# A change to a kernel

A Trainium2 kernel in raw Bass. Each change is traced through the code before it is run; then its result is given, and at the end why.

## The inputs

From the reference program:

~~~python
D_MODEL = 1024
BATCH = 1
SEQ = 512
DEPTH = 1
D_MIX = D_MODEL
HEAD_DIM = 64
D_ATTN = D_MIX // 2
N_HEADS = D_ATTN // HEAD_DIM
D_CONV = D_MIX - D_ATTN
D_IN = 3 * D_ATTN + 2 * D_CONV
CONV_WIDTH = 31
DILATED_BRANCHES = ((128, 1), (512, 4), (2048, 16))
ATTN_BLOCK = 128
N_GROUPS = 4
EXPERTS_PER_GROUP = 8
N_EXPERTS = N_GROUPS * EXPERTS_PER_GROUP
TOP_K_INNER = 2
D_EXPERT = D_MODEL // 2
MOE_BLOCK = 256
NORM_EPS = 1e-6
N_MOD = 6
CHUNK = 64
Q_BLOCK = 128
N_META = 16
SB_HEADS = 8
SB_HEAD_DIM = 64
GLA_HEADS = 4
GLA_HEAD_DK = 128
GLA_HEAD_DV = 256
GATE_RANK = 16
GATE_TAU = 16.0
D_FF = 2816
CONV_W = 3
N_BRANCHES = 2
EPS = 1e-6
SB_WIDTH = SB_HEADS * SB_HEAD_DIM
GLA_K_WIDTH = GLA_HEADS * GLA_HEAD_DK
GLA_V_WIDTH = GLA_HEADS * GLA_HEAD_DV
IN_WIDTHS = (SB_WIDTH, SB_WIDTH, SB_WIDTH, GLA_K_WIDTH, GLA_K_WIDTH, GLA_V_WIDTH, GLA_V_WIDTH, GATE_RANK, N_BRANCHES * D_MODEL)
_drawn_inputs = setup_inputs
def setup_inputs(seed=0):
    out = dict(first_inputs(seed))
    for name, value in second_inputs(seed + 1).items():
        if name != "x":
            out[name + "_2"] = value
    return out
def setup_inputs(seed=0):
    import zlib
    import numpy as np
    out = dict(_drawn_inputs(seed))
    spreads = {}
    factors = {'b_mod': 2.709,
     'g_norm1': 5.246,
     'conv_b': 8.0,
     'conv_ln_g': 7.401,
     'conv_ln_b': 7.242,
     'g_norm2': 3.135,
     'b_router_group': 8.0,
     'b_router_expert': 7.546,
     'gla_head_norm_2': 4.907,
     'norm_mix_post_2': 3.483,
     'norm_ffn_pre_2': 3.2,
     'conv_b_2': 5.098,
     'norm_ffn_post_2': 4.93}
    for name, (base, spread) in spreads.items():
        noise = np.random.default_rng([zlib.crc32(name.encode()), seed]).standard_normal(out[name].shape)
        drawn = base * np.exp(spread * noise) if base else spread * noise
        out[name] = __import__('jax').numpy.asarray(drawn.astype(out[name].dtype))
    for name, factor in factors.items():
        out[name] = (out[name] * factor).astype(out[name].dtype)
    return out
~~~

## The kernel

This version passes the check below. Parts that the changes do not touch are left out, as marked.

~~~python
import math
from contextlib import ExitStack
import concourse.bass as bass
from concourse import mybir
ALU = mybir.AluOpType
ACT = mybir.ActivationFunctionType
F32 = mybir.dt.float32
I32 = mybir.dt.int32
F32R = mybir.dt.float32r
U32 = mybir.dt.uint32
AX_X = mybir.AxisListType.X
P = 128
D = 1024
KT = D // P
SEQ = 512
TT = SEQ // P
META = 16
# ... lines 18 to 23 left out
HEADS, HD = 8, 64
# ... lines 25 to 27 left out
GROUPS, PER_GROUP, EXPERTS, FE = 4, 8, 32, 512
BR = 64
# ... lines 30 to 41 left out
class Steps:
    def __init__(self, eng, sem):
        self.eng, self.sem, self.n = eng, sem, 0
    def __call__(self, ins):
        self.n += 1
        ins.then_inc(self.sem, 1)
        self.eng.wait_ge(self.sem, self.n)
# ... lines 49 to 53 left out
def build_program(nc, a, out):
    ctx = ExitStack()
    with ctx:
        fixed = 24070
        fixed_mem = ctx.enter_context(nc.sbuf_tensor("fixed", [P, fixed], F32))
        psum = ctx.enter_context(nc.psum_tensor("psum", [P, 8, 512], F32))
# ... lines 60 to 62 left out
        place = [0]
# ... lines 64 to 71 left out
        before = region(P)
# ... lines 73 to 83 left out
            def sem(name):
                counter[0] += 1
                return cx.enter_context(nc.semaphore(name, num=counter[0] - 1))
# ... lines 87 to 90 left out
        high1, low1 = (ctx.enter_context(nc.semaphore(f"weights_{part}_parts")) for part in ("high", "low"))
        arrived2 = [ctx.enter_context(nc.semaphore(f"later_weights_arrived{i}")) for i in range(RAW_SLOTS)]
        high_ok, low_ok = (ctx.enter_context(nc.semaphore(f"later_weights_{part}_parts")) for part in ("high", "low"))
# ... lines 94 to 102 left out
        with nc.sbuf_tensor("first_block_memory", [P, 14576], F32) as arena:
# ... lines 104 to 114 left out
        parts_memory = ctx.enter_context(nc.sbuf_tensor("parts_memory", [P, tokens2 + weights2], F32R))
# ... lines 116 to 124 left out
        with nc.sbuf_tensor("linear_memory", [P, 14410], F32) as arena:
# ... lines 126 to 132 left out
        g["arena"] = ctx.enter_context(nc.sbuf_tensor("mix_memory", [P, 5960], F32))
# ... lines 134 to 190 left out
    step(dve.scalar_tensor_tensor(out=acc, in0=w[:, k, :], scalar=g["csil"][:, k:k + 1], in1=acc,
                                  op0=ALU.mult, op1=ALU.add))
# ... lines 193 to 205 left out
def input_projection(g):
    nc, a, psum, arena = g["nc"], g["a"], g["psum"], g["arena"]
# ... lines 208 to 240 left out
    with ExitStack() as cx:
        sem, dma_sem = g["semaphores"](cx)
# ... lines 243 to 337 left out
        def _(act):
# ... lines 339 to 345 left out
            def take(n):
                act.wait_ge(ready, n + 1)
                src, m = psum[:, n % 4 if n < 16 else 4 + n % 4, :], n % 4
                if n < 4:
                    act.activation(uT[:, m, TAPS - 1:TAPS - 1 + SEQ], src, ACT.Copy).then_inc(taken, 1)
                elif n < 8:
                    act.activation(y[:, m, :], src, ACT.Sigmoid).then_inc(taken, 1)
                elif n < 12:
                    act.activation(qT[:, m, :], src, ACT.Copy, scale=HD ** -0.5).then_inc(taken, 1)
                elif n < 16:
                    act.activation(kT[:, m, :], src, ACT.Copy).then_inc(taken, 1)
                else:
                    act.activation(v[:, m, :], src, ACT.Copy).then_inc(taken, 1)
            def spread_taps(s):
                steps = len(range(s, TAPS, SHIFTS))
                for c in range(P // GROUP):
                    act.activation(w4[GROUP * s:GROUP * s + GROUP, :, 0:steps, c],
                                   taps[GROUP * c:GROUP * c + GROUP, :, s::SHIFTS], ACT.Copy).then_inc(spread, 1)
# ... lines 364 to 384 left out
            act.activation(g["cols1"], psum[:, COLS_BANK, 0:N_COLS], ACT.Copy).then_inc(cols_sb, 1)
            act.activation(bias_cols, psum[:, COLS_BANK, N_COLS:N1], ACT.Copy).then_inc(cols_sb, 1)
            act.activation(g["convw"], psum[:, COLS_BANK, N1:N1 + N2], ACT.Copy).then_inc(cols_sb, 1)
            act.activation(g["convw2"], psum[:, COLS_BANK, N1 + N2:N1 + N2 + N3], ACT.Copy).then_inc(cols_sb, 1)
# ... lines 389 to 391 left out
            act.activation(mod_rows, psum[:, MOD_BANK, :], ACT.Copy).then_inc(rows_sb, 1)
# ... lines 393 to 404 left out
        def _(dve):
            step = Steps(dve, dve_step)
            def low_rows(k):
                dve.wait_ge(h_high, k + 1)
                dve.tensor_tensor(hTP[:, 1, k, :], htmp[:, k % 2, :], hTP[:, 0, k, :].bitcast(F32), ALU.subtract).then_inc(h_low, 1)
# ... lines 410 to 501 left out
        last = pe.transpose(g["psum"][:, 4 + k % 4, t * P:(t + 1) * P], g["xn"][:, t, k * P:(k + 1) * P], g["ident"])
    return last
def idle_products(g, pe, bank, count):
    for _ in range(count):
        pe.matmul(g["psum"][:, bank, :], g["ident"], g["constants"], start=True, stop=True)
def zero_stores(g, sp):
    table = g["dram"]["y"].rearrange("(b p) n -> p b n", p=P)
    per = BLOCKS * BR // P // ZERO_STORES
    def until(n):
        for i in range(g["zero_issued"][0], n):
            sp.dma_start(table[:, i * per:(i + 1) * per, :], g["meta"].unsqueeze(1).to_broadcast([P, per, D])).then_inc(
# ... lines 513 to 515 left out
def attention_and_conv(g):
    nc, a, psum, arena = g["nc"], g["a"], g["psum"], g["arena"]
# ... lines 518 to 533 left out
    PAIRS, STEPS = HEADS // 2, HEADS // 2 * TT
# ... lines 535 to 538 left out
    with ExitStack() as cx:
        sem, dma_sem = g["semaphores"](cx)
# ... lines 541 to 544 left out
        dstep = sem("attn_dve_step")
# ... lines 546 to 634 left out
        def _(act):
# ... lines 636 to 641 left out
            def take_probs(s):
# ... lines 643 to 645 left out
                for r in range(2):
                    act.wait_ge(pt_ps, 2 * s + r + 1)
                    act.activation(PT[pair % 2][:, r, 0:i + 1, i * P:(i + 1) * P],
                                   psum[:, T_BANK + r, 0:(i + 1) * P].rearrange("p (j n) -> p j n", j=i + 1), ACT.Copy).then_inc(pt_sb, 1)
# ... lines 650 to 652 left out
            def mod_rows(i):
# ... lines 654 to 661 left out
                act.activation(out, src, ACT.Copy).then_inc(rows_sb, 1)
# ... lines 663 to 683 left out
        def _(dve):
# ... lines 685 to 688 left out
            def diagonals(m):
# ... lines 690 to 692 left out
                dve.tensor_tensor(diag[:, m % 2, :, :], groups.unsqueeze(1).to_broadcast([P, TAP_STEPS * GROUPS_IN, GROUP]),
                                  w.to_broadcast([P, TAP_STEPS * GROUPS_IN, GROUP]), ALU.mult).then_inc(dg, 1)
            def scores(s):
# ... lines 696 to 705 left out
                for r in range(2):
                    u = 2 * s + r
                    dve.wait_ge(s_sb, u + 1)
                    dve.tensor_reduce(nmax[:, u:u + 1], sc[:, s % 3, r, 0:n], AX_X, ALU.max, negate=True).then_inc(mx, 1)
# ... lines 710 to 746 left out
def output_and_routing(g, sem, dma_sem):
    nc, a, psum, late, dram = g["nc"], g["a"], g["psum"], g["late"], g["dram"]
# ... lines 749 to 758 left out
    RL = EXPERTS_AT + EXPERTS
# ... lines 760 to 770 left out
    def room(n):
        used[0] += n
        assert used[0] <= 7184
        return late[:, used[0] - n:used[0]]
    def tiles(n):
        return room(TT * n).rearrange("p (t n) -> p t n", t=TT)
    wr = room(KT * RL).rearrange("p (k n) -> p k n", k=KT)
    rb = room(RL)
    logits, gmax, gidx, gexp = tiles(RL), tiles(8), tiles(8), tiles(4)
    gsum, ngm, chosen_group = room(TT), room(TT), room(TT)
    other, elog, emax, eidx = tiles(GROUPS), tiles(EXPERTS), tiles(8), tiles(8)
    chosen = tiles(2)
    gap, gap_exp, den = room(TT), room(TT), room(TT)
# ... lines 784 to 789 stand in the diff
    row_at, ended, expert_col, more_f = room(1), room(EXPERTS), room(1), room(1)[0:1, :]
    dest_early, dest_late = room(2 * TT), room(2 * TT)
    row_in, row_base, unused = room(1), room(FIRST_MORE), room(FIRST_MORE)
    counts, spot, sent, is_twin, is_spot, from_spot = (room(EXPERTS) for _ in range(6))
    most, most_at, twin, surplus = room(8), room(8), room(1), room(1)
    held = room(FIRST_MORE)
    g["used_rows"] = used_rows = small[:, 288:288 + FIRST_MORE].bitcast(I32)
    BIG = 1.5 * 2 ** 29
    ready, taken = sem("mix_in_psum"), sem("mix_taken")
    loads = dma_sem("router_loaded")
    ids_ok, wr_ok, eps_ok = sem("ids_built"), sem("router_pads"), sem("eps_ready")
    x1, ssq, root = sem("x1_ready"), sem("x1_squares"), sem("x1_root")
    h2s, h2_high, h2_low = sem("h2_ready"), sem("h2_high_parts"), sem("h2_low_parts")
    dstep = sem("routing_dve_step")
    t_ps, t_sb = sem("h2T_in_psum"), sem("h2T_ready")
    r_ps, both_ok, rank_ps = sem("logits_in_psum"), sem("choices_ready"), sem("ranks_in_psum")
    neg_ok, gexp_ok, gap_ok, gap_exp_ok = sem("max_negated"), sem("group_exp"), sem("gap_ready"), sem("gap_exp")
    vr, rt, z_ok, conv_out = sem("variance_ready"), sem("root_ready"), sem("conv_normed"), sem("swish_written")
    column_ok, row_ps = sem("expert_column"), sem("expert_row_in_psum")
    routed = sem("blocks_known")
    def route_sync(sp):
        sp.dma_start(g2, a["g_norm2"].to_broadcast([P, D])).then_inc(loads, 16)
        sp.dma_start(wr[:, :, 0:GROUPS], a["w_router_group"][0].rearrange("(p k) n -> p k n", p=P)).then_inc(loads, 16)
        sp.dma_start(wr[:, :, EXPERTS_AT:], a["w_router_expert"][0].rearrange("(p k) n -> p k n", p=P)).then_inc(loads, 16)
        sp.dma_start(rb[:, 0:GROUPS], a["b_router_group"].to_broadcast([P, GROUPS])).then_inc(loads, 16)
        sp.dma_start(rb[:, EXPERTS_AT:], a["b_router_expert"].to_broadcast([P, EXPERTS])).then_inc(loads, 16)
        load_expert(g, sp, 0)
        load_expert(g, sp, 1)
        for i, (sem, count) in enumerate(((ready, 2 * TT - 1), (ready, 2 * TT), (h2s, 2 * TT), (h2_low, TT), (r_ps, TT)), 2):
# ... lines 819 to 822 left out
    def route_pool(pool):
# ... lines 824 to 826 left out
        pool.iota(row_base.bitcast(I32), [[2 * BR, FIRST_MORE]], base=0, channel_multiplier=2).then_inc(ids_ok, 1)
        pool.iota(row_in.bitcast(I32), [[0, 1]], base=0, channel_multiplier=1).then_inc(ids_ok, 1)
        pool.iota(row_at.bitcast(I32), [[0, 1]], base=-BR, channel_multiplier=BR).then_inc(ids_ok, 1)
        pool.wait_ge(g["table_zeroed"], 16 * ZERO_STORES)
    def route_pe(pe):
# ... lines 832 to 874 left out
        idle_products(g, pe, 0, 4)
# ... lines 876 to 878 left out
        rows = lambda x: x.rearrange("p t n -> p (t n)")
        pe.matmul(psum[:, 7, 0:P], g["before"], rows(both), start=True, stop=False)
# ... lines 881 to 887 stand in the diff
    def route_act(act):
        act.wait_ge(vr, 1)
# ... lines 890 to 895 left out
        for t in range(TT):
# ... lines 897 to 900 left out
            for half in range(2):
                act.wait_ge(t_ps, 2 * t + half + 1)
                act.activation(h2T[:, 4 * half:4 * half + 4, t * P:(t + 1) * P],
                               psum[:, 4 + half, :].rearrange("p (k n) -> p k n", k=4), ACT.Copy).then_inc(t_sb, 1)
            act.activation(h2P[:, 0, t, :], h2[:, t, :], ACT.Copy).then_inc(h2_high, 1)
        act.wait_ge(neg_ok, 1)
        for t in range(TT):
            act.activation(gexp[:, t, :], logits[:, t, 0:GROUPS], ACT.Exp, bias=ngm[:, t:t + 1],
# ... lines 909 to 915 stand in the diff
            dve.wait_ge(ready, i + 1)
            cols = slice(512 * n, 512 * n + 512)
# ... lines 918 to 921 left out
            part = slice(64 * n, 64 * n + 64)
            h2_part = h2[:, t, :].rearrange("p (k n) -> p k n", k=KT)[:, :, part]
            step(dve.tensor_tensor(h2_part, strided(res[:, t, cols], KT), sc2.rearrange("p (k n) -> p k n", k=KT)[:, :, part],
                                   ALU.mult))
        def low_rows(t):
            dve.wait_ge(h2_high, t + 1)
            dve.tensor_tensor(h2P[:, 1, t, :], h2[:, t, :], h2P[:, 0, t, :].bitcast(F32), ALU.subtract).then_inc(h2_low, 1)
# ... lines 929 to 972 left out
        step(dve.scalar_tensor_tensor(out=sc2.rearrange("p (k n) -> p k n", k=KT), in0=sc2.rearrange("p (k n) -> p k n", k=KT),
                                      scalar=1.0, in1=strided(g2, KT), op0=ALU.add, op1=ALU.mult))
# ... lines 975 to 984 left out
        step(dve.tensor_scalar(row_base[BR:, :], row_base[BR:, :], 1.0 - 2 * BR, None, ALU.add))
        step(dve.tensor_scalar(row_in[BR:, :], row_in[BR:, :], -float(BR), None, ALU.add))
# ... lines 987 to 993 left out
            if t in (1, 2):
                low_rows(t - 1)
# ... lines 996 to 1003 stand in the diff
        step(dve.tensor_copy(twin, most_at[:, 0:1].bitcast(U32)))
        step(dve.tensor_scalar(twin, twin, float(FIXED - TWIN), None, ALU.add))
        step(dve.tensor_scalar(is_twin, from_spot, twin[:, 0:1], None, ALU.is_equal))
        step(dve.scalar_tensor_tensor(out=counted, in0=is_twin, scalar=-float(BR), in1=counts, op0=ALU.mult, op1=ALU.add))
        step(dve.tensor_scalar(counted, counted, 31.5 - BR, BIG, ALU.add, ALU.add))
# ... lines 1009 to 1011 left out
        step(dve.scalar_tensor_tensor(out=spot, in0=is_spot, scalar=twin[:, 0:1], in1=spot, op0=ALU.mult, op1=ALU.subtract))
        step(dve.tensor_tensor(spot, spot, iota[:, 0:EXPERTS], ALU.add))
        step(dve.scalar_tensor_tensor(out=sent, in0=spot, scalar=TWIN + 0.5, in1=spot, op0=ALU.is_ge, op1=ALU.add))
# ... lines 1015 to 1021 stand in the diff
        step(dve.scalar_tensor_tensor(out=where, in0=by_tile(sent), scalar=float(BR), in1=where, op0=ALU.mult, op1=ALU.add))
# ... lines 1023 to 1030 stand in the diff
        step(dve.scalar_tensor_tensor(out=counted, in0=is_spot, scalar=surplus[:, 0:1], in1=counted, op0=ALU.mult, op1=ALU.subtract))
        step(dve.tensor_copy(held[:, 0:TWIN + 1], counted[:, 0:TWIN + 1]))
        step(dve.tensor_scalar(held[:, TWIN + 1:TWIN + 2], most[:, 0:1], -float(BR), None, ALU.add))
        step(dve.tensor_copy(held[:, TWIN + 2:], counted[:, TWIN + 1:]))
        step(dve.tensor_scalar(unused, held, row_in[:, 0:1], float(2 ** 20), ALU.is_le, ALU.mult))
        step(dve.tensor_tensor(unused, unused, row_base, ALU.add))
# ... lines 1037 to 1044 stand in the diff
        step(dve.tensor_scalar(dest_late, dest_at, float(FIRST_MORE * BR - 1), None, ALU.max))
        step(dve.tensor_copy(dest.rearrange("p (t k) -> p k t", k=2), by_choice(dest_early)))
        step(dve.tensor_copy(dest_more.rearrange("p (t k) -> p k t", k=2), by_choice(dest_late)))
        step(dve.tensor_scalar(more_f, ends[0:1, EXPERTS:EXPERTS + 1], 1.0 / BR, None, ALU.mult))
        step(dve.tensor_copy(more[:, 0:1], more_f))
        dve.wait_ge(row_ps, 1)
        step(dve.tensor_scalar(expert_of, psum[0:1, 6, 0:MORE], float(EXPERTS - 1), None, ALU.min))
        dve.wait_ge(gexp_ok, TT)
        dve.wait_ge(gap_exp_ok, 1)
        step(dve.tensor_scalar(den, gap_exp, 1.0, None, ALU.add))
        step(dve.tensor_tensor(den, den, gsum, ALU.mult))
        wt = weight.rearrange("p (t k) -> p t k", k=2)
        step(dve.reciprocal(wt[:, :, 0], den))
        dve.tensor_tensor(wt[:, :, 1], wt[:, :, 0], gap_exp, ALU.mult).then_inc(routed, 1)
    return route_sync, route_pool, route_pe, last_route_pe, route_act, route_dve, routed
EXPERT_SLOTS = 7
BATCH = 4
BC = BATCH * BR
LOADS = 3 * EXPERTS
MORE_SLOTS = [0, 1, 4]
MORE_USES = [len(range(slot, LOADS, EXPERT_SLOTS)) for slot in MORE_SLOTS]
PAIRS = KT // 2
# ... lines 1067 to 1083 left out
def experts(g):
    nc, psum, dram, late, arena = g["nc"], g["psum"], g["dram"], g["late"], g["arena"]
    ident = g["ident"]
    g["expert_slots"] = slots = expert_slots(g)
    pick = g["parts_memory"][:, 0:TT * BC].rearrange("p (t n) -> p t n", t=TT)
    xT = arena[:, 1024:5120].rearrange("p (i k n) -> p i k n", i=2, k=KT)
# ... lines 1090 to 1095 left out
    BX, BG, BU, BH, BY = 0, 2, 3, 4, 5
# ... lines 1097 to 1112 left out
    with ExitStack() as cx:
        sem, dma_sem = g["semaphores"](cx)
        w_in = g["expert_arrived"]
        w_read, seen = sem("weights_read"), sem("stores_seen")
        pick_ok, picked_step, moved = sem("choice_ready"), sem("choice_step"), sem("places_moved")
        x_ps, xt_ok = sem("xT_in_psum"), sem("xT_ready")
        silu_ok, h_ok, h_seen, ht_ps, ht_ok = sem("silu_ready"), sem("hidden_ready"), sem("hidden_seen"), sem("hT_in_psum"), sem("hT_ready")
        y_sb, y_more, y_st = sem("y_ready"), dma_sem("y_more_stored"), [dma_sem(f"y_stored{i}") for i in range(Y_SLOTS)]
        used_ok, order_ok = sem("used_rows_known"), sem("order_known")
# ... lines 1122 to 1127 stand in the diff
        own_ok = sem("own_rows_chosen")
        own_pick = late[:, 5136:5648].rearrange("p (t i n) -> p t i n", t=TT, i=2)
# ... lines 1130 to 1135 left out
        def y_rows(b, h):
            return dram["y"].rearrange("(b r) n -> r b n", r=BR)[:, bass.ds(b, 1), 512 * h:512 * h + 512]
        def blocks_more(eng):
            eng.wait_ge(routed, 1)
# ... lines 1140 to 1167 left out
        def _(pool):
            def store(b, j):
                pool.wait_ge(y_sb, b + 1)
                pool.indirect_dma_start(
                    out=dram["y"].rearrange("r (h n) -> (r h) n", h=2),
                    out_offset=bass.IndirectOffsetOnAxis(ap=g["used_rows"][:, b:b + 1].bitcast(U32), axis=0),
                    in_=yb[j], in_offset=None, bounds_check=2 * BLOCKS * BR - 1, oob_is_err=False).then_inc(y_st[j], 16)
# ... lines 1175 to 1189 left out
        def _(pe):
            def select(s, u, part):
                bank = BX + u % 2
                if part == 0:
                    wait(pe, xt_ok, s - 1)
                for t in range(TT):
                    for i in range(2):
                        last = pe.matmul(psum[:, bank, part * BC:part * BC + BC], h2P[:, i, t, (2 * u + part) * P:(2 * u + part + 1) * P],
                                         pick[:, t, :], start=(t == 0 and i == 0), stop=(t == TT - 1 and i == 1))
                if part == 1:
                    last.then_inc(x_ps, 1)
# ... lines 1201 to 1207 stand in the diff
                w = slots[slot].rearrange("p (k n) -> p k n", k=KT)
                for k in range(KT):
# ... lines 1210 to 1213 left out
            def turn_h(b):
                pe.wait_ge(h_ok, b + 1)
                wait(pe, ht_ok, b)
                if not isinstance(b, int):
                    pe.nop().then_inc(h_seen, 1)
                for q in range(4):
                    for h in range(2):
                        last = pe.matmul(psum[half(h), BH, q * BR:(q + 1) * BR], hb[half(h), q * BR:(q + 1) * BR],
                                         ident[half(h), half(h)], start=True, stop=True)
                last.then_inc(ht_ps, 1)
            def down(b, slot, arrived):
# ... lines 1225 to 1228 left out
                for q in range(4):
                    for h in range(2):
                        last = pe.matmul(psum[half(h), BY, :], hT[:, q * BR:(q + 1) * BR], w[:, q, 512 * h:512 * h + 512],
                                         start=(q == 0), stop=(q == 3))
                last.then_inc(w_read, 1)
            def gate_and_up(b, batch, x, where):
                pe.wait_ge(xt_ok, batch * PAIRS + PAIRS)
# ... lines 1236 to 1242 left out
                    last = pe.transpose(psum[:, 6, t * P:(t + 1) * P], own_pick[:, t, :, :].rearrange("p i n -> p (i n)"), ident)
                last.then_inc(own_ps, 1)
# ... lines 1245 to 1263 stand in the diff
                batch, n = divmod(b, BATCH)
# ... lines 1265 to 1270 stand in the diff
                down(b, *where[2])
                if b == LAST - 2:
# ... lines 1273 to 1275 left out
            combine_pe(pe, n)
        @block.scalar
# ... lines 1278 to 1285 stand in the diff
                act.activation(hb.rearrange("p (k n) -> p k n", k=4), strided(psum[:, BG, 0:256], 4), ACT.Silu).then_inc(silu_ok, 1)
            def more_rows(i):
                for u in range(PAIRS):
                    take_x((i + EXPERTS // BATCH) * PAIRS + u, 0, u)
# ... lines 1290 to 1292 left out
                for h in range(2):
                    act.dma_start(y_rows(b, h), yb[1][half(h), :].unsqueeze(1)).then_inc(y_more, 16)
            route_act(act)
            for u in range(PAIRS):
                take_x(u, 0, u)
            for b in range(FIRST_MORE):
                gate(b)
                s = PAIRS + b
                if b < EXPERTS:
                    take_x(s, s // PAIRS % 2, s % PAIRS)
                if b == LAST - 1:
                    act.wait_ge(own_ps, 1)
                    act.activation(own_rows, psum[:, 6, :], ACT.Copy).then_inc(g["own_sb"], 1)
# ... lines 1306 to 1308 left out
            act.wait_ge(w_read, n * 3 + 3 * FIRST_MORE)
            combine_act(act)
# ... lines 1311 to 1319 stand in the diff
                wait(dve, x_ps, batch * PAIRS)
                for t in range(TT):
                    step(first_choice(t))
# ... lines 1323 to 1329 stand in the diff
                dve.wait_ge(w_read, b * 3 + 2)
                h = hb.rearrange("p (k n) -> p k n", k=4)
# ... lines 1332 to 1336 left out
            def take_y(b):
# ... lines 1338 to 1340 left out
                if not isinstance(b, int):
                    dve.wait_ge(y_more, b * 32 - 32 * FIRST_MORE)
                dve.tensor_tensor(yb[j], psum[:, BY, :], g["gt2"][:, 0:512], ALU.mult).then_inc(y_sb, 1)
            def choose_own():
                dve.wait_ge(routed, 1)
# ... lines 1346 to 1359 left out
            def choose_more_rows(i):
                turn, batch, n = i - 1, i + EXPERTS // BATCH, 0
                dve.wait_ge(x_ps, batch * PAIRS)
                for t in range(TT):
                    for choice in (first_choice, second_choice):
                        n += 1
                        if n < 2 * TT:
# ... lines 1367 to 1373 stand in the diff
                b = i + EXPERTS
                choose_more_rows(i)
# ... lines 1376 to 1382 stand in the diff
                if b == EXPERTS - BATCH + 1:
                    choose_own()
                hidden(b)
                take_h(b)
                take_y(b)
            n = blocks_more(dve)
            loop(dve, n, more_rows, lambda: mix_more(dve))
            combine_dve(dve)
RAW_SLOTS, RAW = 3, 2048
PIECE2 = 1024
W_SLOTS = 4
class Parts:
# ... lines 1395 to 1400 left out
        self.last = [max(p for p, piece in enumerate(pieces) if piece[0] == c) for c in range(len(chunks))]
# ... lines 1402 to 1436 left out
    def high(self, act, p):
        if p >= len(self.pieces):
            return
        c, _, _, before, _ = self.pieces[p]
        act.wait_ge(self.arrived[c % RAW_SLOTS], 16 * (c // RAW_SLOTS + 1))
        if before in self.done:
# ... lines 1443 to 1445 left out
        act.activation(out, raw, ACT.Copy).then_inc(self.high_ok, 1)
    def low(self, dve, p):
# ... lines 1448 to 1452 left out
        dve.tensor_tensor(out, raw, high.bitcast(F32), ALU.subtract).then_inc(self.low_ok, 1)
# ... lines 1454 to 1471 left out
        for cut, k, where, before in cuts:
# ... lines 1473 to 1534 left out
def turned(pe, out, w, x, lo, width, k_tiles=KT, m0=0):
    for k in range(k_tiles):
        last = three(pe, out, lambda part: w(part)[:, k, m0:m0 + P], lambda part: x(part)[:, k, lo:lo + width],
                     k == 0, k == k_tiles - 1)
# ... lines 1539 to 1547 left out
        last = pe.matmul(out[at:at + META, :], lead[:, k, :], w[:, k, :], start=(k < 4), stop=(k >= 4))
# ... lines 1549 to 1551 left out
        last = dve.tensor_tensor(dst, dst, src[LEAD_GROUP * i:LEAD_GROUP * i + META, :], ALU.add)
# ... lines 1553 to 1557 left out
def combine(g, sem, dma_sem):
    a, psum, rows_memory, dram = g["a"], g["psum"], g["rows_memory"], g["dram"]
# ... lines 1560 to 1571 left out
    mixed, mixed_ps, dstep = sem("rows_mixed"), sem("rows_in_psum"), sem("combine_dve_step")
# ... lines 1573 to 1578 left out
    def prepare_sync(sp):
# ... lines 1580 to 1582 left out
        sp.dma_start(gpre, a["norm_mix_pre_2"].to_broadcast([P, D])).then_inc(loads, 16)
        sp.dma_start(gfin, a["g_final"].rearrange("(a n) -> a n", a=1).to_broadcast([P, D])).then_inc(loads, 16)
# ... lines 1585 to 1603 left out
    def place(part, i, half):
# ... lines 1605 to 1614 left out
    def finish_dve(dve):
        step = Steps(dve, dstep)
# ... lines 1617 to 1636 left out
        def low_rows(i):
            for half in range(2):
# ... lines 1639 to 1641 left out
                dve.tensor_tensor(out, src, high.bitcast(F32), ALU.subtract).then_inc(hn_low, 1)
# ... lines 1643 to 1675 left out
    def finish_act(act):
        def take_lead():
            for half in range(2):
                act.wait_ge(hn_ps, half + 1)
                act.activation(lead[:, 4 * half:4 * half + 4, :], place(0, 0, half)[1], ACT.Copy).then_inc(lead_sb, 1)
# ... lines 1681 to 1685 left out
        def take(i):
            for half in range(2):
                act.wait_ge(hn_ps, 2 * i + half + 1)
                out, src = place(0, i, half)
                act.activation(out, src, ACT.Copy).then_inc(hn_high, 1)
# ... lines 1691 to 1750 left out
UP_PARTS = ((META - HISTORY, 256 + HISTORY), (META + 256, 256))
Z_AT = {3: 0, 2: 128, 1: 384, 0: 768}
Z_META = 1280
Z_ALL = Z_META + L2
K_ROWS, LATER_KEYS = META + 2 * P, META + 2 * P
def stick_breaking(g):
    nc, a, psum, arena, big = g["nc"], g["a"], g["psum"], g["arena"], g["big"]
# ... lines 1758 to 1780 left out
    with ExitStack() as cx:
        sem, dma_sem = g["semaphores"](cx)
        ready, taken, zeroed = sem("sb_projection_in_psum"), sem("sb_projection_taken"), sem("sb_pads_set")
        z_ps, z_sb, soft, sp_ok, dstep = sem("z_in_psum"), sem("z_ready"), sem("log_term_ready"), sem("softplus_ready"), sem("sb_dve_step")
# ... lines 1785 to 1794 left out
        def _(pe):
            for n in range(EARLY):
                pe.nop().then_inc(ready, 1)
            def project(n):
# ... lines 1799 to 1802 left out
                lo, width = columns_of(first, i)
                turned(pe, psum[:, BANKS[n % 8], 0:width], w, x, lo, width).then_inc(ready, 1)
# ... lines 1805 to 1839 left out
            def scores(h):
                for n, (i, r, bank, at) in enumerate(PIECES):
# ... lines 1842 to 1848 left out
                    else:
                        t = int(i)
                        lo, first = META + t * P, (0, P, META, META + P)[t]
# ... lines 1852 to 1909 left out
        def _(act):
            def take_projection(n):
# ... lines 1912 to 1914 left out
                lo, width = columns_of(first, half)
# ... lines 1916 to 1928 left out
            def take_rows(r):
# ... lines 1930 to 1935 left out
                act.activation(v[0:rows, t, c * 256:(c + 1) * 256], psum[0:rows, row_bank(n), 0:256], ACT.Copy).then_inc(taken, 1)
# ... lines 1937 to 1953 left out
            def take(h):
                lo = 64 * (h % 2)
                act.wait_ge(pv_ps, 3 * h + 2)
                act.activation(sbT[lo:lo + 64, h // 2, META:], psum[0:HD, 5, :], ACT.Copy).then_inc(pv_sb, 1)
                act.wait_ge(pv_ps, 3 * h + 3)
                act.wait_ge(q_ps, h + 1)
                act.activation(sbT[lo:lo + 64, h // 2, 0:META], psum[0:HD, 6, 0:META], ACT.Copy).then_inc(pv_sb, 1)
# ... lines 1961 to 1984 left out
        def _(dve):
# ... lines 1986 to 2005 left out
            def add_other_keys(h):
                lo = 64 * (h % 2)
# ... lines 2008 to 2021 left out
            def exponent(h, n):
# ... lines 2023 to 2025 left out
                if i == "m":
                    rows, lo, w = META, Z_META, META
                elif i == "x":
                    rows, lo, w = META, Z_META + META, 512
                else:
                    rows, lo, w = P, Z_AT[i], (TT - i) * P
                dve.tensor_tensor(s[0:rows, lo:lo + w], z[0:rows, lo:lo + w], psum[0:rows, bank, 0:w], ALU.subtract).then_inc(arg_ok, 1)
# ... lines 2033 to 2065 left out
def gated_linear(g):
    nc, a, psum, arena, big, small = g["nc"], g["a"], g["psum"], g["arena"], g["big"], g["small"]
# ... lines 2068 to 2113 left out
    with ExitStack() as cx:
        sem, dma_sem = g["semaphores"](cx)
# ... lines 2116 to 2119 left out
        astep, dstep = sem("gla_act_step"), sem("gla_dve_step")
# ... lines 2121 to 2139 left out
        def _(pe):
# ... lines 2141 to 2213 left out
            for c, (c0, n) in enumerate(span):
# ... lines 2215 to 2233 left out
                lo, width = UP_PARTS[c % 2]
                turned(pe, psum[:, 7, 0:width], w, x, lo, width).then_inc(gr_ps, 1)
# ... lines 2236 to 2249 left out
        def _(act):
# ... lines 2251 to 2303 left out
            def take_oT(c):
                c0, n = span[c]
                for i in range(2):
                    act.wait_ge(oT_ps, 2 * c + i + 1)
                    act.activation(oT[:, 4 * i:4 * i + 4, c0:c0 + n],
                                   psum[:, 5 + i, :].rearrange("p (k n) -> p k n", k=4)[:, :, 0:n], ACT.Copy).then_inc(oT_ok, 1)
            for c, (c0, n) in enumerate(span):
                act.wait_ge(kd_ps, c + 1)
                act.activation(kd[0:n, c % 2, :], psum[0:n, 0, :], ACT.Copy).then_inc(kd_sb, 1)
# ... lines 2313 to 2329 left out
                act.activation(gr[:, c, 0:width], psum[:, 7, 0:width], ACT.Copy).then_inc(gr_sb, 1)
# ... lines 2331 to 2334 left out
        def _(dve):
# ... lines 2336 to 2342 left out
                step(dve.scalar_tensor_tensor(out=masks[:, l, :], in0=xor, scalar=1.0, in1=g["before"], op0=ALU.is_equal,
                                              op1=ALU.mult))
# ... lines 2345 to 2353 left out
            def exponents(l):
# ... lines 2355 to 2357 left out
                dve.tensor_tensor(eright, mid, right, ALU.subtract).then_inc(diff, 1)
# ... lines 2359 to 2440 left out
    def __init__(self, g, sem, small_at, meta_first=False):
# ... lines 2442 to 2451 left out
        for i, bank in enumerate(banks):
# ... lines 2453 to 2466 left out
        for i, bank in enumerate(banks):
            c = slice(512 * i, 512 * i + 512)
            step(dve.scalar_tensor_tensor(out=tmp[0:n, c], in0=self.g["psum"][0:n, bank, :], scalar=rstd, in1=gain[0:n, c],
                                          op0=ALU.mult, op1=ALU.mult))
# ... lines 2471 to 2474 left out
def mix_and_project(g):
    nc, a, psum, arena, big, small = g["nc"], g["a"], g["psum"], g["arena"], g["big"], g["small"]
# ... lines 2477 to 2484 left out
    part, squares = arena[:, 0:D], arena[:, D:2 * D]
# ... lines 2486 to 2492 left out
    bank = lambda n: psum[:, BANKS[n % 4], 0:UP_PARTS[n % 2][1]]
    gate_of = lambda n: tmp[:, n % 2, 0:UP_PARTS[n % 2][1]]
    with ExitStack() as cx:
        sem, dma_sem = g["semaphores"](cx)
# ... lines 2497 to 2500 left out
        mixed, m_high, m_low, dstep = sem("mix_ready"), sem("mix_high"), sem("mix_low"), sem("mix_dve_step")
# ... lines 2502 to 2510 left out
        def place(i, t, h):
# ... lines 2512 to 2515 left out
        def _(pe):
# ... lines 2517 to 2571 left out
            lo, width = UP_PARTS[0]
# ... lines 2573 to 2576 left out
        def _(act):
# ... lines 2578 to 2581 left out
            def high_output(n):
                act.wait_ge(gated, n + 1)
                act.activation(half(xP[:, 0], n), half(oT, n), ACT.Copy).then_inc(o_high, 1)
# ... lines 2585 to 2602 left out
            for k in range(4):
                act.activation(sbP[:, 0, k, :], sbT[:, k, :], ACT.Copy).then_inc(sb_high, 1)
# ... lines 2605 to 2608 left out
            for n in range(16):
                act.wait_ge(mixed, n + 1)
                act.activation(half(xP[:, 0], n), half(sg_gla, n), ACT.Copy).then_inc(m_high, 1)
# ... lines 2612 to 2625 left out
            def take(t):
                for h in range(2):
                    act.wait_ge(hn_ps, 2 * t + h + 1)
                    out, src = place(0, t, h)
                    act.activation(out, src, ACT.Copy).then_inc(hn_high, 1)
# ... lines 2631 to 2646 left out
        def _(dve):
            step = Steps(dve, dstep)
            def low_output(n):
                dve.wait_ge(o_high, n + 1)
                dve.tensor_tensor(half(xP[:, 1], n), half(oT, n), half(xP[:, 0], n).bitcast(F32), ALU.subtract).then_inc(o_low, 1)
# ... lines 2652 to 2662 left out
            for k in range(4):
                dve.wait_ge(sb_high, k + 1)
                dve.tensor_tensor(sbP[:, 1, k, :], sbT[:, k, :], sbP[:, 0, k, :].bitcast(F32), ALU.subtract).then_inc(sb_low, 1)
# ... lines 2666 to 2673 left out
            def low_mix(n):
                dve.wait_ge(m_high, n + 1)
                dve.tensor_tensor(half(xP[:, 1], n), half(sg_gla, n), half(xP[:, 0], n).bitcast(F32), ALU.subtract).then_inc(m_low, 1)
# ... lines 2677 to 2701 left out
            def low_rows(t):
                for h in range(2):
# ... lines 2704 to 2706 left out
                    dve.tensor_tensor(out, src, high.bitcast(F32), ALU.subtract).then_inc(hn_low, 1)
# ... lines 2708 to 2718 left out
        def _(sp):
            sp.dma_start(gain, a["norm_mix_post_2"].to_broadcast([P, D])).then_inc(loads, 16)
            sp.dma_start(gpre, a["norm_ffn_pre_2"].to_broadcast([P, D])).then_inc(loads, 16)
# ... lines 2722 to 2724 left out
def feed_forward(g):
    nc, a, psum, arena, big, small = g["nc"], g["a"], g["psum"], g["arena"], g["big"], g["small"]
# ... lines 2727 to 2732 left out
    gain, part, squares = (arena[:, o:o + D] for o in (0, D, 2 * D))
# ... lines 2734 to 2739 left out
    with ExitStack() as cx:
        sem, dma_sem = g["semaphores"](cx)
        loads, stored = dma_sem("ffn_gain_loaded"), dma_sem("output_stored")
        ready, taken, dstep = sem("ffn_in_psum"), sem("ffn_taken"), sem("ffn_dve_step")
# ... lines 2744 to 2749 left out
        def _(pe):
# ... lines 2751 to 2757 left out
            for m in range(FM):
                w = parts.use(pe, UP_AT + 2 * m)
                for i, (lo, width) in enumerate(UP_PARTS):
# ... lines 2761 to 2763 left out
                    else:
                        turned(pe, bank(n)[:, 0:width], w, tokens, lo, width).then_inc(ready, 1)
# ... lines 2766 to 2789 left out
        def high_product(act, m):
            if m < FM:
# ... lines 2792 to 2794 left out
                act.activation(prodP[:, m % AHEAD, 0, :], products[m], ACT.Copy).then_inc(prod_high, 1)
        def low_product(dve, m):
            if m < FM:
                dve.wait_ge(prod_high, m + 1)
                dve.tensor_tensor(prodP[:, m % AHEAD, 1, :], products[m], prodP[:, m % AHEAD, 0, :].bitcast(F32),
                                  ALU.subtract).then_inc(prod_low, 1)
        @block.scalar
        def _(act):
            for m in range(FM):
# ... lines 2804 to 2806 left out
                for i, (_, width) in enumerate(UP_PARTS):
                    act.wait_ge(ready, 3 * m + i + 1)
                    act.activation(up[:, m % 2, at:at + width], psum[:, BANKS[(3 * m + i) % 6], 0:width], ACT.Copy).then_inc(taken, 1)
# ... lines 2810 to 2864 left out
        def _(sp):
            sp.dma_start(gain, a["norm_ffn_post_2"].to_broadcast([P, D])).then_inc(loads, 16)
# ... lines 2867 to 2892 left out
~~~

## The check

Each version is built for the chip and then run in the instruction-level simulator with its race detector on. The run must end, and the outputs must be finite and agree with the reference within bounds. A version can fail by a data race, a semaphore race, a deadlock, NaN or inf, wrong values, a read of memory that it has not written, or a refusal by the build. The simulator fills memory that was never written with NaN and refuses most reads of bytes that still belong to an earlier tile.

## Change 1, to the kernel above

~~~diff
--- before.py
+++ after.py
@@ -784,6 +784,8 @@
     hot = room(2 * TT * EXPERTS).rearrange("p (k t n) -> p k t n", k=2, t=TT)
     both, earlier, where = tiles(EXPERTS), tiles(EXPERTS), tiles(EXPERTS)
     picked = room(2 * TT * EXPERTS).rearrange("p (k t n) -> p k t n", k=2, t=TT)
+    first_base, first_rank, first_over = room(2 * TT), room(2 * TT), room(2 * TT)
+    g["first_place"] = first_place = room(2 * TT)
     over = tiles(EXPERTS)
     dest_at = room(2 * TT)
     counted, filled, shift, ends, expert_row = room(EXPERTS), room(EXPERTS), room(EXPERTS), room(EXPERTS + 1), room(EXPERTS)
@@ -881,7 +883,7 @@
         pe.matmul(psum[:, 7, 0:P], ones, rows(earlier), start=False, stop=True)
         pe.matmul(psum[:, 7, P:P + EXPERTS], ones, both[:, TT - 1, :], start=True, stop=False)
         pe.matmul(psum[:, 7, P:P + EXPERTS], ones, earlier[:, TT - 1, :], start=False, stop=True).then_inc(rank_ps, 1)
-        idle_products(g, pe, 0, 4)
+        idle_products(g, pe, 0, 2)
     def last_route_pe(pe):
         pe.wait_ge(column_ok, 1)
         pe.matmul(psum[0:1, 6, 0:MORE], expert_col, ident[:, 0:MORE], start=True, stop=True).then_inc(row_ps, 1)
@@ -909,7 +911,7 @@
                            accum_out=gsum[:, t:t + 1]).then_inc(gexp_ok, 1)
         act.wait_ge(gap_ok, 1)
         act.activation(gap_exp, gap, ACT.Exp).then_inc(gap_exp_ok, 1)
-    def route_dve(dve, choose_rows):
+    def route_dve(dve, choose_first_rows):
         step = Steps(dve, dstep)
         def half_rows(t, n):
             i = 2 * t + n
@@ -996,8 +998,21 @@
         low_rows(2)
         choose(TT - 1)
         low_rows(TT - 1)
+        by_tile = lambda x: x.unsqueeze(1).to_broadcast([P, TT, EXPERTS])
+        by_choice = lambda x: x.rearrange("p (k t) -> p k t", k=2)
+        flat_choices = lambda x: x.rearrange("p k t n -> p k (t n)")
+        dve.tensor_scalar(ngm, gmax[:, :, 0], -1.0, None, ALU.mult).then_inc(neg_ok, 1)
+        dve.tensor_tensor(gap, emax[:, :, 1], emax[:, :, 0], ALU.subtract).then_inc(gap_ok, 1)
+        step(dve.tensor_scalar(by_choice(first_base), chosen.rearrange("p t k -> p k t"), float(BR), None, ALU.mult))
         dve.wait_ge(rank_ps, 1)
         ranks = psum[:, 7, 0:P].rearrange("p (t n) -> p t n", t=TT)
+        step(dve.tensor_tensor(flat_choices(picked), flat_choices(hot), psum[:, 7, 0:P].unsqueeze(1).to_broadcast([P, 2, TT * EXPERTS]),
+                               ALU.mult))
+        step(dve.tensor_reduce(first_rank, picked.rearrange("p k t n -> p (k t) n"), AX_X, ALU.add))
+        step(dve.tensor_scalar(first_over, first_rank, BR - 0.5, float(BC * BATCH), ALU.is_ge, ALU.mult))
+        step(dve.tensor_tensor(first_base, first_base, first_rank, ALU.add))
+        step(dve.tensor_tensor(first_place, first_base, first_over, ALU.add))
+        choose_first_rows()
         step(dve.tensor_copy(counts, psum[:, 7, P:P + EXPERTS]))
         step(dve.max(most, counts[:, FIXED:]))
         step(dve.max_index(most_at.bitcast(U32), most, counts[:, FIXED:]))
@@ -1015,7 +1030,6 @@
         step(dve.tensor_tensor(sent, sent, is_twin, ALU.add))
         step(dve.scalar_tensor_tensor(out=shift, in0=sent, scalar=-float(BR), in1=ends[:, 0:EXPERTS], op0=ALU.mult, op1=ALU.add))
         step(dve.tensor_scalar(shift, shift, float((FIRST_MORE - 1) * BR), None, ALU.add))
-        by_tile = lambda x: x.unsqueeze(1).to_broadcast([P, TT, EXPERTS])
         step(dve.scalar_tensor_tensor(out=where, in0=by_tile(is_twin), scalar=-float(BR), in1=ranks, op0=ALU.mult, op1=ALU.add))
         step(dve.scalar_tensor_tensor(out=over, in0=where, scalar=BR - 0.5, in1=by_tile(shift), op0=ALU.is_ge, op1=ALU.mult))
         step(dve.tensor_tensor(where, over, where, ALU.add))
@@ -1023,8 +1037,7 @@
         step(dve.tensor_tensor(picked.rearrange("p k t n -> p k (t n)"), hot.rearrange("p k t n -> p k (t n)"),
                                where.rearrange("p t n -> p (t n)").unsqueeze(1).to_broadcast([P, 2, TT * EXPERTS]), ALU.mult))
         step(dve.tensor_reduce(place, picked.rearrange("p k t n -> p (k t) n"), AX_X, ALU.add))
-        by_choice = lambda x: x.rearrange("p (k t) -> p k t", k=2)
-        choose_rows()
+        step(dve.tensor_scalar(place, place, -float(BC), None, ALU.add))
         dve.tensor_copy(order, spot[0:1, :]).then_inc(g["order_ok"], 1)
         step(dve.tensor_tensor(surplus, most[:, 0:1], counts[:, TWIN:TWIN + 1], ALU.subtract))
         step(dve.scalar_tensor_tensor(out=counted, in0=is_twin, scalar=surplus[:, 0:1], in1=counts, op0=ALU.mult, op1=ALU.subtract))
@@ -1037,8 +1050,6 @@
         dve.tensor_copy(used_rows, unused).then_inc(g["used_ok"], 1)
         step(dve.tensor_scalar(ended, ends[:, 1:], row_at[:, 0:1], None, ALU.is_le))
         dve.tensor_reduce(expert_col, ended, AX_X, ALU.add).then_inc(column_ok, 1)
-        dve.tensor_scalar(ngm, gmax[:, :, 0], -1.0, None, ALU.mult).then_inc(neg_ok, 1)
-        dve.tensor_tensor(gap, emax[:, :, 1], emax[:, :, 0], ALU.subtract).then_inc(gap_ok, 1)
         step(dve.tensor_scalar(dest_at, place, float(BC), None, ALU.add))
         step(dve.tensor_scalar(own, dest_at, -float(LAST * BR), None, ALU.add))
         step(dve.tensor_scalar(dest_early, dest_at, float(LAST * BR), None, ALU.min))
@@ -1122,6 +1133,7 @@
         g["used_ok"], g["order_ok"] = used_ok, order_ok
         route_sync, route_pool, route_pe, last_route_pe, route_act, route_dve, routed = output_and_routing(g, sem, dma_sem)
         expert_of, order, more, place, iota, h2P = g["expert_of"], g["order"], g["more"], g["place"], g["iota"], g["h2P"]
+        first_place, first_ok = g["first_place"], sem("first_rows_chosen")
         g["y_sb"], g["w_read"] = y_sb, w_read
         own_ps = sem("own_rows_in_psum")
         g["own_ps"], g["diag_ok"], g["own_sb"] = own_ps, sem("weight_diagonals_built"), sem("own_rows_turned")
@@ -1201,7 +1213,7 @@
             def select_next(b, part):
                 s = PAIRS + b
                 if s % PAIRS == 0 and part == 0:
-                    pe.wait_ge(pick_ok, s // PAIRS + 1)
+                    pe.wait_ge(pick_ok, s // PAIRS)
                 select(s, s % PAIRS, part)
             def project(bank, x, slot, arrived):
                 pe.wait_ge(w_in[slot], arrived)
@@ -1245,19 +1257,32 @@
             def more_rows(i):
                 b, batch = i + EXPERTS, i + EXPERTS // BATCH
                 where = [(slot, i * 16 + 16 * uses) for slot, uses in zip(MORE_SLOTS, MORE_USES)]
-                pe.wait_ge(pick_ok, batch + 1)
+                pe.wait_ge(pick_ok, batch)
                 for u in range(PAIRS):
                     select(batch * PAIRS + u, u, 0)
                     select(batch * PAIRS + u, u, 1)
                 gate_and_up(b, batch, xT[:, 0, :, 0:BR], where)
                 turn_h(b)
                 down(b, *where[2])
+            def select_first():
+                def part_of_tile(u, part, t, bank, lo):
+                    for i in range(2):
+                        last = pe.matmul(psum[:, bank, lo:lo + BC], h2P[:, i, t, (2 * u + part) * P:(2 * u + part + 1) * P], pick[:, t, :],
+                                         start=(t == 0 and i == 0), stop=(t == TT - 1 and i == 1))
+                    return last
+                for t in range(TT):
+                    pe.wait_ge(first_ok, t + 1)
+                    for u in range(PAIRS - 1):
+                        for part in range(2):
+                            last = part_of_tile(u, part, t, 2 * u + part, 0)
+                        if t == TT - 1:
+                            last.then_inc(x_ps, 1)
+                for part in range(2):
+                    for t in range(TT):
+                        last = part_of_tile(PAIRS - 1, part, t, 6, part * BC)
+                last.then_inc(x_ps, 1)
             route_pe(pe)
-            pe.wait_ge(pick_ok, 1)
-            for u in range(PAIRS):
-                select(u, u, 0)
-                select(u, u, 1)
-            last_route_pe(pe)
+            select_first()
             for b in range(FIRST_MORE):
                 q = spot_of(b)
                 where = [(i % EXPERT_SLOTS, 16 * (i // EXPERT_SLOTS + 1)) for i in range(3 * q, 3 * q + 3)]
@@ -1265,6 +1290,8 @@
                 gate_and_up(b, batch, xT[:, batch % 2, :, BR * n:BR * n + BR], where)
                 if b < EXPERTS:
                     select_next(b, 0)
+                if b == 0:
+                    last_route_pe(pe)
                 turn_h(b)
                 if b < EXPERTS:
                     select_next(b, 1)
@@ -1278,8 +1305,11 @@
         def _(act):
             def take_x(s, i, u):
                 act.wait_ge(x_ps, s + 1)
-                act.activation(xT[:, i, 2 * u:2 * u + 2, :], psum[:, BX + u % 2, :].rearrange("p (k n) -> p k n", k=2),
-                               ACT.Copy).then_inc(xt_ok, 1)
+                if isinstance(s, int) and s < PAIRS - 1:
+                    x = psum[:, 2 * u:2 * u + 2, 0:BC]
+                else:
+                    x = psum[:, 6 if isinstance(s, int) and s < PAIRS else BX + u % 2, :].rearrange("p (k n) -> p k n", k=2)
+                act.activation(xT[:, i, 2 * u:2 * u + 2, :], x, ACT.Copy).then_inc(xt_ok, 1)
             def gate(b):
                 act.wait_ge(w_read, b * 3 + 1)
                 wait(act, ht_ps, b)
@@ -1311,9 +1341,9 @@
         @block.vector
         def _(dve):
             step = Steps(dve, picked_step)
-            def first_choice(t):
+            def first_choice(t, place=place):
                 return dve.tensor_scalar(found[:, t % 2, :], iota, place[:, t:t + 1], None, ALU.is_equal)
-            def second_choice(t):
+            def second_choice(t, place=place):
                 return dve.scalar_tensor_tensor(out=pick[:, t, :], in0=iota, scalar=place[:, TT + t:TT + t + 1],
                                                 in1=found[:, t % 2, :], op0=ALU.is_equal, op1=ALU.add)
             def choose_rows(batch):
@@ -1323,7 +1353,7 @@
                     if t < TT - 1:
                         step(second_choice(t))
                 second_choice(TT - 1).then_inc(pick_ok, 1)
-                dve.wait_ge(pick_ok, batch + 1)
+                dve.wait_ge(pick_ok, batch)
                 step(dve.tensor_scalar(place, place, -float(BC if batch < EXPERTS // BATCH else BR), None, ALU.add))
             def hidden(b):
                 dve.wait_ge(silu_ok, b + 1)
@@ -1367,7 +1397,7 @@
                             choice(t).then_inc(moved, 1)
                             dve.wait_ge(moved, turn * 2 * TT + n)
                 second_choice(TT - 1).then_inc(pick_ok, 1)
-                dve.wait_ge(pick_ok, batch + 1)
+                dve.wait_ge(pick_ok, batch)
                 dve.tensor_scalar(place, place, -float(BR), None, ALU.add).then_inc(moved, 1)
                 dve.wait_ge(moved, turn * 2 * TT + 2 * TT)
             def more_rows(i):
@@ -1376,7 +1406,11 @@
                 hidden(b)
                 take_h(b)
                 take_y(b)
-            route_dve(dve, lambda: choose_rows(0))
+            def choose_first_rows():
+                for t in range(TT):
+                    step(first_choice(t, first_place))
+                    second_choice(t, first_place).then_inc(first_ok, 1)
+            route_dve(dve, choose_first_rows)
             for b in range(FIRST_MORE):
                 if b % BATCH == 0 and b < EXPERTS:
                     choose_rows(b // BATCH + 1)
~~~

### Trace

1. The hunks in order:
   - Four `room(2 * TT)` buffers are added (32 columns of `late`): `first_base`, `first_rank`, `first_over`, `first_place`.
   - The idle products into bank 0 drop from 4 to 2.
   - The `route_dve` parameter is renamed.
   - `ngm`/`neg_ok` and `gap`/`gap_ok` move ahead of the `rank_ps` wait. A first place is computed from `chosen` and bank 7, then `choose_first_rows()` runs.
   - `by_tile` and `by_choice` move up. `choose_rows()` is replaced by a plain subtraction of `BC` from `place`.
   - A new semaphore `first_ok` appears.
   - `select_next` and PE `more_rows` wait for a `pick_ok` value one lower.
   - `select_first` writes banks 0 to 5 and 6.
   - `last_route_pe(pe)` moves into the block loop, at `b == 0`.
   - `take_x` gets two source forms.
   - The choice helpers take `place`. The DVE `pick_ok` waits drop by one. `choose_first_rows` is defined.

2. Space. Each new room is 2*4 = 8 columns, so 32 columns or 128 bytes per partition. The assertion `used[0] <= 7184` covers them, but its total cannot be formed because lines 760 to 770 are left out. The growth is small.

3. New DVE arithmetic. `chosen.rearrange("p t k -> p k t")` and `by_choice(first_base)` are both [P, 2, 4]. `picked` and `hot` flatten to [P, 2, 128], and the broadcast of `psum[:, 7, 0:P]` has the same shape. Only one tensor input lies in PSUM, which the Trainium skill's page "PSUM — Partial Sum Buffer" allows for VectorE. `first_rank` receives 8 reduced values. Place = chosen*64 + rank, plus 256*4 = 1024 when rank >= 63.5, so an overflowing row lies outside 0..255. `chosen` must be the expert number and experts 0 to 3 must keep their spots. `FIXED` and `TWIN` are in left-out lines, so that stays unproved.

4. `place` bookkeeping. Earlier, `choose_rows(0)` ended with `place - BC`. The added step subtracts the same 256, and `dest_at = place + BC` recovers the original value. `choose_rows(1)` therefore starts from the same state. This closes.

5. Moved `ngm` and `gap`. They read `gmax` and `emax`, filled by `choose`. ACT still waits for `neg_ok` and `gap_ok`, and `den` still follows `gexp_ok` and `gap_exp_ok`. Nothing opens here.

6. PSUM in `select_first`. For u = 0, 1, 2 the banks are 2u+part = 0..5, columns 0:256, with one open group per bank across t = 0..3, so no `start` clears another group's bits. For u = 3, bank 6 takes part 0 in columns 0:256 to its stop, then part 1 in 256:512. The second start clears bits but keeps data, and part 0 has ended. Bank 7 is untouched while DVE reads ranks.

7. `take_x` for s = 0, 1, 2 reads `psum[:, 2u:2u+2, 0:BC]`. For s = 3 it reads bank 6, and for s = 4 it reads `BX + 0`. `x_ps` reaches 3 after the last tile of u = 2 and 4 after bank 6. Increments come in u order, so the waits s + 1 = 1, 2, 3, 4 match. `gate_and_up` writes banks 2 and 3 only after `xt_ok >= 0*4 + 4`, so ACT has finished reading them.

8. `found` in `choose_first_rows`. `second_choice(t)` is not stepped, and `first_choice(t + 2)` rewrites the same half. Between them stands `step(first_choice(t + 1))`, a waited later instruction on the same strict FIFO engine. `choose_rows(1)` overwrites `pick` only after `wait(dve, x_ps, 4)`, when all of `select_first` has completed. Both uses are covered.

9. `pick_ok` counts. The first batch now signals `first_ok` (1 to 4) and gives no `pick_ok`. `choose_rows(1)` raises `pick_ok` to 1 and waits for 1. The middle `choose_rows(4)` raises it to 4, and `choose_rows(8)`, called at b = 28, to 8. PE at b = 0 has s = 4 and waits for 4//4 = 1. At b = 16 it waits for 5, and at b = 28 for 8. The values agree, so what remains is who can reach the first increment.

10. Can PE reach `last_route_pe` before DVE needs it? PE order after `select_first` at b = 0 is:
    - `gate_and_up(0, ...)`;
    - `select_next(b, 0)`, since 0 < 32;
    - `if b == 0: last_route_pe(pe)`.

    Inside `select_next(0, 0)`, s = PAIRS + 0 with PAIRS = KT // 2 = 4. The test `s % PAIRS == 0 and part == 0` is true, so PE executes `pe.wait_ge(pick_ok, 1)`.

11. Who gives `pick_ok` = 1? Its printed increments are `second_choice(TT - 1).then_inc(pick_ok, 1)` in `choose_rows` and in `choose_more_rows`. `choose_first_rows` increments `first_ok`, not `pick_ok`. `choose_rows(b // BATCH + 1)` is first called in the loop after `route_dve(dve, choose_first_rows)` has been issued. `route_dve` contains, unchanged, `dve.wait_ge(row_ps, 1)` before `expert_of` is read from bank 6. DVE's stream therefore blocks there until `row_ps` is 1.

12. Who gives `row_ps` = 1? Only the matmul in `last_route_pe`, `.then_inc(row_ps, 1)`, which PE issues after the wait of step 10. PE waits for `pick_ok >= 1`, DVE must first pass `row_ps >= 1`, and `row_ps` needs PE past its wait. The cycle has two members and no other source. Before the change, `last_route_pe(pe)` stood ahead of the block loop, so the row product was issued before PE waited for the second batch. The skill's page on debugging hangs calls this an unsatisfiable set of waits.

13. Could anything break the cycle? `column_ok` comes earlier in `route_dve` and does not depend on PE's loop, but PE never reaches that wait. ACT goes through `take_x` 0 to 3 and `gate(0)`, then `take_x(4)` stalls on `x_ps >= 5`. ACT increments neither semaphore. No schedule avoids it.

14. Weighing. Steps 3 and 2 leave left-out values open, but neither shows a fault, and values are only compared after a run that ends. The cycle between `pick_ok` and `row_ps` is certain on every schedule, at the first block. The forecast is that the run stops with PE at `pick_ok` 1 and DVE at `row_ps` 1.

Verdict before the run: it deadlocks (chance of passing: 3 in 100).

### Result

The version deadlocked.

~~~text
DeadlockException: Deadlock detected!
simulate(): machine quiescent with 7 timeline(s) still parked — deadlock:
  Core 0: DVE waits for PE, PE waits for DVE.
  The program has branches, so an instruction said to be still to come may never run.
  Core 0: DVE is stuck at I-6982 (TensorScalarPtr, kernel.py:1062): expert_row_in_psum (Sem234) is 0 and must be >= 1. PE I-3320 (Matmult, kernel.py:889) would add 1, but comes 9 instructions after I-3310, where PE is stuck.
  Core 0: PE is stuck at I-3310 (EventSemaphore, just before kernel.py:1209): choice_ready (Sem195) is 0 and must be >= 1. DVE I-7008 (TensorScalarPtr, kernel.py:1347) would add 1, but comes 13 instructions after I-6982, where DVE is stuck; 9 more instructions would add to it.
  Core 0: PL is stuck at I-2838 (RegisterMove, just before kernel.py:1183): y_ready (Sem205) is 0 and must be >= 1. DVE I-7018 (TensorTensor, kernel.py:1373) would add 1, but comes 18 instructions after I-6982, where DVE is stuck; 34 more instructions would add to it.
  Core 0: SP is stuck at I-17550 (FusedRegOps, just before kernel.py:1086): weights_read (Sem193) is 2 and must be >= 3. PE I-3347 (Matmult, kernel.py:1243) would add 1, but comes 34 instructions after I-3310, where PE is stuck; 102 more instructions would add to it.
  Core 0: ACT is stuck at I-6300 (Activation, kernel.py:1312): xT_in_psum (Sem198) is 4 and must be >= 5. PE I-3337 (Matmult, kernel.py:1209) would add 1, but comes 25 instructions after I-3310, where PE is stuck; 39 more instructions would add to it.
~~~

## Trying a fix

Steps 10 to 12 found this cycle: PE's wait for choice_ready (0, needs 1) is pick_ok in select_next(0, 0); DVE's wait for expert_row_in_psum (0, needs 1) is row_ps. The moved last_route_pe must precede select_next, but follow gate_and_up, whose xt_ok wait frees bank 6.

~~~diff
--- before.py
+++ after.py
@@ -1289,8 +1289,8 @@
                 batch, n = divmod(b, BATCH)
                 gate_and_up(b, batch, xT[:, batch % 2, :, BR * n:BR * n + BR], where)
+                if b == 0:
+                    last_route_pe(pe)
                 if b < EXPERTS:
                     select_next(b, 0)
-                if b == 0:
-                    last_route_pe(pe)
                 turn_h(b)
                 if b < EXPERTS:
~~~

DVE reaches column_ok without PE's block loop, and weights_read at 2 shows gate_and_up(0) completed while DVE was parked. The row product then raises row_ps, DVE reaches choose_rows(1), and pick_ok rises to 1. Bank 6 is safe because xt_ok is already 4. No count or space total changes. The remaining risk is what the deadlock hid: the first places' values and what stands behind the two waits. A pass is likely. Chance of passing: 86 in 100.

The patched version passed the check.

The pass confirms that the cycle is gone, and the check found no second fault behind it. The patched version was not run on a chip. The patch cures the fault and keeps the change: the first rows are still chosen ahead of the row product, and `last_route_pe(pe)` still stands inside the block loop. That the two counts of `weights_read` come from `gate_and_up(0)` rests on left-out lines, with which the printed waits for `b * 3 + 1` and `b * 3 + 2` agree; the count does not show whether DVE was already parked then. "must precede select_next" is too strong: moving DVE's `dve.wait_ge(row_ps, 1)` and what follows it behind `choose_rows(1)` would also break the cycle.

## Why change 1 failed

A wait blocks every later instruction of its engine, so two engines hang when the increment that each one waits for stands behind the wait of the other. Before the change, `last_route_pe(pe)` stood ahead of the block loop, and `choose_rows(0)` ran inside `route_dve` ahead of the `row_ps` wait. A chip would hang too: the Trainium skill's page on debugging hangs lists unsatisfiable waits as a cause.

The trace in hindsight. The forecast was right. Steps 10 to 12 decided it, and the message confirms both waits, both producers and their order. Step 13 also foretold ACT's stall at `x_ps >= 5`. Step 3 left open whether experts 0 to 3 keep their spots, because `FIXED` and `TWIN` are left out; the patched version keeps that early placement and passes, so the doubt is settled for this check's inputs only. Step 2's space total could not be formed, and the build of both versions settles it. Step 5's claim that `choose` fills `gmax` and `emax` rests on left-out lines.

To carry over. When a change moves a producing instruction later on its engine, or a wait ahead of it, list every wait it now stands behind, and follow each to its increment: none may come, on the consumer engine or through a chain of other engines, only after a wait on that producer. Here the moved `row_ps` matmul came to stand behind `pick_ok`, which DVE gives only after `row_ps`.
